# A change to a kernel

A Trainium2 kernel in raw Bass. Each change is traced through the code before it is run; then its result is given, and at the end why.

## The inputs

From the reference program:

~~~python
D_MODEL = 1024
BATCH = 1
SEQ = 1024
DEPTH = 1
GRID_W = 64
CTX_LEN = 256
N_MIXERS = 3
HY_ORDER = 2
HY_FILTER_WIDTH = 64
HY_EMB_DIM = 33
HY_INNER_MLPS = 2
HY_DECAY_TARGET = 1e-2
HY_SHORT_DECAY_PCT = 0.3
HY_LONG_DECAY_PCT = 1.5
RW_HEAD_DIM = 64
RW_HEADS = D_MODEL // RW_HEAD_DIM
RW_DECAY_LORA = max(32, int(round(1.8 * D_MODEL ** 0.5 / 32)) * 32)
RW_A_LORA = max(32, int(round(1.8 * D_MODEL ** 0.5 / 32)) * 32)
RW_GATE_LORA = max(32, int(round(0.6 * D_MODEL ** 0.8 / 32)) * 32)
RW_GN_EPS = 64e-5
FN_GROUPS = 8
FN_GROUP_DIM = D_MODEL // FN_GROUPS
N_EXPERTS = 16
EC_CAPACITY = 2
D_FF_EXPERT = 2 * D_MODEL
LN_EPS = 1e-5
ADALN_EPS = 1e-6
DEEPNORM_ALPHA = (2 * DEPTH) ** 0.25
DEEPNORM_BETA = (8 * DEPTH) ** -0.25
F32 = jnp.float32
CHUNK = 64
CONV_W = 5
POOL_WINDOWS = (2, 4, 8, 16)
POOL_DIM = D_MODEL // 4
POOL_GROUP = POOL_DIM // len(POOL_WINDOWS)
SSD_DIM = 3 * D_MODEL // 8
SSD_HEAD_DIM = 64
SSD_HEADS = SSD_DIM // SSD_HEAD_DIM
SSD_GROUPS = 2
def setup_inputs(seed=0):
    out = dict(first_inputs(seed))
    for name, value in second_inputs(seed + 1).items():
        if name != "x":
            out[name + "_2"] = value
    return out
def setup_inputs(seed=0):
    import zlib
    import numpy as np
    out = dict(_drawn_inputs(seed))
    spreads = {}
    factors = {'hy_b_in': 2.868,
     'hy_conv_b': 3.181,
     'hy_f_freq': 8.0,
     'hy_b_out': 3.708,
     'ctx_2': 4.204,
     'c_ctx_2': 6.07,
     'norm1_g_2': 3.027,
     'norm2_g_2': 5.609,
     'pool_scale_2': 7.371,
     'ssd_conv_b_2': 8.0,
     'ssd_d_2': 200.0,
     'ssd_norm_g_2': 5.367,
     'gdn_norm_g_2': 8.0}
    for name, (base, spread) in spreads.items():
        noise = np.random.default_rng([zlib.crc32(name.encode()), seed]).standard_normal(out[name].shape)
        drawn = base * np.exp(spread * noise) if base else spread * noise
        out[name] = __import__('jax').numpy.asarray(drawn.astype(out[name].dtype))
    for name, factor in factors.items():
        out[name] = (out[name] * factor).astype(out[name].dtype)
    return out
~~~

## The kernel

This version passes the check below. Parts that the changes do not touch are left out, as marked.

~~~python
import math
from collections import namedtuple
from contextlib import ExitStack
import concourse.bass as bass
import numpy as np
from concourse import mybir
F32 = mybir.dt.float32
U32 = mybir.dt.uint32
ALU = mybir.AluOpType
ACT = mybir.ActivationFunctionType
AX_X = mybir.AxisListType.X
ds = bass.ds
P = 128
# ... lines 14 to 16 left out
TT = T // P
BANK = 512
HALF = T // BANK
# ... lines 20 to 47 left out
    at = 0
# ... lines 49 to 72 left out
        self.engine, self.sem, self.base, self.n = engine, sem, 0, 0
# ... lines 74 to 77 left out
    def wait(self, n=None):
# ... lines 79 to 82 left out
MV_COLS = 4 * BANK
# ... lines 84 to 93 left out
def ada_columns(m, group, bank=COL_BANK, at=ADA_AT):
# ... lines 95 to 98 left out
def matvec(nc, m, lhs, k, w, bank=ROW_BANK):
    for j in range(4):
        last = nc.tensor.matmul(m.ps[32 * j:32 * j + 32, bank, :], lhs[:, k, :], w[:, j * BANK:(j + 1) * BANK],
                                start=(k == 0), stop=(k == KT - 1))
    return last
def rows_to_columns(nc, m, rows, group, bank=COL_BANK, at=ADA_AT):
# ... lines 105 to 110 left out
        last = nc.tensor.matmul(out, rows[:, b * P:(b + 1) * P], rhs, start=True, stop=True)
    return last
def load_input_chunk(sp, m, kind, c):
    at = kind * D + c * BANK
    sp.dma_start(m.w_in[:, c], m.dram["hy_w_in"][:, :, at:at + BANK]).then_inc((m.ahead.w0, m.ahead.w1)[c], 16)
# ... lines 116 to 124 left out
def setup_stage(nc, m):
# ... lines 126 to 132 left out
    T_BANKS, H = 6, TT // 2
    BY_ACT = KT + 6
    with (
        nc.sbuf_tensor("pos_rows", [P, TT, BANK], F32) as pos_rows,
        nc.sbuf_tensor("pos_cols", [P, BANK], F32) as pos_cols,
# ... lines 138 to 141 left out
        nc.sbuf_tensor("mod_row", [P, BANK], F32) as row,
# ... lines 143 to 149 left out
    ):
        c_at, c2_at = COLS["c"][0], COLS["c2"][0]
        mlp_ps = m.ps[:, 0, :]
        half = lambda h: slice(h * H, (h + 1) * H)
        evacuated = lambda g: (s.hT0, g + 1) if g < KT else (s.hT1, g - KT + 1) if g < BY_ACT else (s.hT0, KT + g - BY_ACT + 1)
        @block.sync
        def _(sp):
# ... lines 157 to 160 left out
            sp.dma_start(pos_cols[:], m.dram["pos"][:, 0, BANK:D]).then_inc(s.x0, 16)
            for t in range(TT):
                sp.dma_start(m.X[:, t, :], m.dram["x"][:, t, :]).then_inc(x_in[t], 16)
                sp.dma_start(pos_rows[:, t, :], m.dram["pos"][:, t, 0:BANK]).then_inc(x_in[t], 16)
# ... lines 165 to 173 left out
        def _(act):
# ... lines 175 to 188 left out
            nc.scalar.activation(rstd[:, half(0)], rstd[:, half(0)], ACT.Sqrt).then_inc(s.std, 1)
# ... lines 190 to 196 left out
            nc.scalar.activation(rstd[:, half(1)], rstd[:, half(1)], ACT.Sqrt).then_inc(s.std, 1)
            act.wait_ge(s.mod, 2)
            for g in [*range(KT), *range(BY_ACT, 2 * KT)]:
                k, h = g % KT, g // KT
                act.wait_ge(s.hT_mm, g + 1)
                nc.scalar.activation(hT[:, k, h * BANK:(h + 1) * BANK], m.ps[:, g % T_BANKS, :], ACT.Identity,
                                     bias=m.mod[:, k:k + 1], scale=m.mod[:, KT + k:KT + k + 1]).then_inc(s.hT0, 1)
        @block.tensor
        def _(pe):
            pe.wait_ge(s.params, 64)
            for layer in range(3):
# ... lines 208 to 211 left out
                for rows in (slice(0, FW), slice(FW, P)):
# ... lines 213 to 241 left out
        def _(v):
# ... lines 243 to 257 left out
            def arrive(t):
                v.wait_ge(x_in[t], 48 if t == 0 else 32)
                st.did(nc.vector.tensor_tensor(m.X[:, t, 0:BANK], m.X[:, t, 0:BANK], pos_rows[:, t, :], ALU.add))
                st.link(nc.vector.tensor_tensor(m.X[:, t, BANK:D], m.X[:, t, BANK:D], pos_cols[:], ALU.add))
                for h in range(2):
                    st.did(nc.vector.bn_stats(mom[:, t, h, :], m.X[:, t, h * BANK:(h + 1) * BANK]))
                st.wait()
                st.did(nc.vector.bn_aggr(mv[:, t, :], mom[:, t, :, :].rearrange("p a b -> p (a b)")))
            def spread(h):
                st.wait()
                nc.vector.tensor_scalar(rstd[:, half(h)], mv[:, half(h), 1], ADALN_EPS, None, ALU.add).then_inc(s.var, 1)
            def inverse(h):
                v.wait_ge(s.std, h + 1)
                st.link(nc.vector.reciprocal(rstd[:, half(h)], rstd[:, half(h)]))
# ... lines 272 to 281 left out
            nc.vector.scalar_tensor_tensor(off[:, half(0)], mv[:, half(0), 0], -1.0, rstd[:, half(0)], ALU.mult, ALU.mult).then_inc(s.inv, 1)
# ... lines 283 to 295 left out
            for g in range(KT, BY_ACT):
                k = g - KT
                v.wait_ge(s.hT_mm, g + 1)
                nc.vector.tensor_scalar(hT[:, k, BANK:T], m.ps[:, g % T_BANKS, :], m.mod[:, KT + k:KT + k + 1], m.mod[:, k:k + 1],
                                        ALU.mult, ALU.add).then_inc(s.hT1, 1)
def hyena_in_stage(nc, m):
    s = signals(nc, "in", "tables u_mm u_ready conv tr_mm staged pads bias vec mv0 mv1 mv_mm mv_row mv_col mods "
                            "w3pq gen_mm gen_read pair sums norm_mm taps", "stored0 stored1 kept0 kept1")
    with (
# ... lines 305 to 308 left out
        nc.sbuf_tensor("mod_row2", [P, BANK], F32) as mv_rows,
# ... lines 310 to 315 left out
    ):
# ... lines 317 to 360 left out
        def _(pool):
# ... lines 362 to 366 left out
            for half in stored:
                pool.wait_ge(half, KINDS * (NQ // 2) * 16)
        @block.tensor
        def _(pe):
# ... lines 371 to 394 left out
            def filter_pair(g):
# ... lines 396 to 399 left out
                for a in range(2):
                    rows = slice(a * FW, (a + 1) * FW)
# ... lines 402 to 414 left out
            for unit in range(UNITS):
# ... lines 416 to 419 left out
                for h in range(HALF):
# ... lines 421 to 423 left out
                    for k in range(KT):
                        last = nc.tensor.matmul(m.ps[:, g % 2, :], ring[:, c, k, (mt % 4) * P:(mt % 4 + 1) * P],
                                                hT[:, k, h * BANK:(h + 1) * BANK], start=(k == 0), stop=(k == KT - 1))
# ... lines 427 to 441 left out
        def _(act):
            act.wait_ge(s.pads, 2)
            for unit in range(UNITS):
# ... lines 445 to 449 left out
                for h in range(HALF):
                    g = 2 * unit + h
                    act.wait_ge(s.u_mm, g + 1)
                    nc.scalar.activation(ub[:, mt % 2, 1 + h * BANK:1 + (h + 1) * BANK], m.ps[:, g % 2, :],
# ... lines 454 to 462 left out
        def _(v):
# ... lines 464 to 556 left out
            for half in stored:
                v.wait_ge(half, KINDS * (NQ // 2) * 16)
# ... lines 559 to 572 left out
def long_conv_stage(nc, m):
# ... lines 574 to 592 left out
    ):
# ... lines 594 to 622 left out
        def _(pe):
            def sums(n, half, u, terms):
                for i, (table, src, r) in enumerate(terms):
                    for a in range(2):
                        last = nc.tensor.matmul(m.ps[:, n % RING, half * Q:(half + 1) * Q], m.dft[:, table, a, u * P:(u + 1) * P],
# ... lines 628 to 649 left out
            def back(i):
                pe.wait_ge(s.y, 2 * i + 2)
                for r in range(4):
                    if i:
                        pe.wait_ge(s.inv_read, 4 * (i - 1) + r + 1)
                    for a in range(2):
                        for u in range(U):
                            for half in range(2):
                                last = nc.tensor.matmul(m.ps[:, INV + r, a * Q:(a + 1) * Q],
                                                        m.dft[:, BACK + 2 * r + half, u, a * P:(a + 1) * P], y[:, i % 2, r, half, u, :],
                                                        start=(u == 0 and half == 0), stop=(u == U - 1 and half == 1))
# ... lines 661 to 772 left out
def load_projection(sp, m, d_w):
    for h, sem in enumerate((m.ahead.w0, m.ahead.w1)):
        sp.dma_start(m.w_out[:, :, h * BANK:(h + 1) * BANK], d_w[:, :, h * BANK:(h + 1) * BANK]).then_inc(sem, 16)
# ... lines 776 to 806 left out
def gate_row(nc, m, s, gate, out, bank, by=1.0):
# ... lines 808 to 820 left out
def mixer_out_stage(nc, m, name, deep, gate, scale, shift, d_router):
# ... lines 822 to 826 left out
    with (
# ... lines 828 to 832 left out
        nc.sbuf_tensor(f"{name}_tmp", [P, 2, BANK], F32) as tmp,
# ... lines 834 to 844 left out
        nc.sbuf_tensor(f"{name}_late_row", [P, BANK if deep else 1], F32) as late_row,
        nc.Block() as block,
    ):
        late_in = (s.late0, s.late1, s.late2, s.late3)
        LATE_SLOTS = len(GROUPS_LATE) * MV_SLOTS
        def late_slot(n):
            if n % 4 < 2:
                return late_w[:, n % 4]
            half = m.w_out[:, KT // 2 * (n % 4 - 2):KT // 2 * (n % 4 - 1), :]
            return half.rearrange("p k d -> p (k d)").rearrange("p (k n) -> p k n", n=MV_COLS)
# ... lines 855 to 911 left out
        def _(pe):
            for t in range(TT):
                if t == 1:
                    gate_pe(pe, diag)
                for h in range(2):
# ... lines 917 to 921 left out
                    for k in range(KT):
                        last = nc.tensor.matmul(m.ps[:, 2 + g % 4, :], m.mixT[:, k, t * P:(t + 1) * P],
                                                w[:, k, h * BANK:(h + 1) * BANK], start=(k == 0), stop=(k == KT - 1))
# ... lines 925 to 976 left out
            for j, src in enumerate((top, topf)):
                for g in range(GROUPS):
                    rows = slice(g * LISTS, (g + 1) * LISTS)
# ... lines 980 to 986 left out
        def _(act):
# ... lines 988 to 994 left out
            def turned(g):
                h, k = g // KT, g % KT
                act.wait_ge(s.tr_mm, g + 1)
                nc.scalar.activation(hT[:, k, h * BANK:(h + 1) * BANK], m.ps[:, 2 + g % 4, :], ACT.Identity,
# ... lines 999 to 1012 left out
            nc.scalar.activation(aff[:], aff[:], ACT.Exp).then_inc(s.sexp, 1)
# ... lines 1014 to 1021 left out
        def _(v):
# ... lines 1023 to 1031 left out
            def close(t):
                x = m.X[:, t, :]
                for h in range(2):
                    g = 2 * t + h
                    v.wait_ge(s.out_mm, g + 1)
                    nc.vector.tensor_tensor(tmp[:, h, :], m.ps[:, 2 + g % 4, :], gr[:, h * BANK:(h + 1) * BANK], ALU.mult
# ... lines 1038 to 1041 left out
                both = tmp[:].rearrange("p a b -> p (a b)")
# ... lines 1043 to 1047 left out
            def stats(t, mean_var, out, sem, eps):
                for h in range(2):
                    st.did(nc.vector.bn_stats(mom[:, t, h, :], m.X[:, t, h * BANK:(h + 1) * BANK]))
# ... lines 1051 to 1081 left out
            for g in range(KT + 1, 2 * KT, 2):
                k = g - KT
                v.wait_ge(s.tr_mm, g + 1)
                nc.vector.tensor_scalar(hT[:, k, BANK:T], m.ps[:, 2 + g % 4, :], scale[:, k:k + 1], shift[:, k:k + 1], ALU.mult, ALU.add
# ... lines 1086 to 1098 left out
            for r in range(ROUNDS):
                rows, slot = slice((r % GROUPS) * LISTS, (r % GROUPS + 1) * LISTS), r // GROUPS
                now = lists[rows, slot, :] if r else m.ps[0:LISTS, 6, :]
                st.link(nc.vector.max(top[rows, slot, :], now))
                if r + 1 < ROUNDS:
                    after = slice(((r + 1) % GROUPS) * LISTS, ((r + 1) % GROUPS + 1) * LISTS)
# ... lines 1105 to 1134 left out
def context_ahead(nc, m, s):
# ... lines 1136 to 1138 left out
    def on_vector(v):
        v.wait_ge(m.ahead.ctx, 16)
        for t in range(CT):
            for h in range(2):
                nc.vector.bn_stats(mom[:, t, h, :], ctx[:, t, h * BANK:(h + 1) * BANK]).then_inc(s.ctx_stat, 1)
# ... lines 1144 to 1159 left out
def input_weights(q):
    if q < CTX_CHUNKS_W - 1:
        return slice(q * PER_CHUNK * P, (q + 1) * PER_CHUNK * P)
    if q == CTX_CHUNKS_W - 1:
        return slice(PROJ_T * P, PROJ_W)
    c = q - CTX_CHUNKS_W
    return slice(c * PER_CHUNK * P, min((c + 1) * PER_CHUNK * P, PROJ_W))
# ... lines 1167 to 1170 left out
def experts_stage(nc, m, name, d_gate, d_up, d_down, nf, scale, shift, gate, by=1.0, before_next=False):
# ... lines 1172 to 1177 left out
    s = signals(nc, name, "wg0 wg1 wu0 wu1 wd0 wd1 xt_mm xt g_mm act u_mm hid ht_mm ht d_mm y_read diag gate_mm gate "
# ... lines 1179 to 1191 left out
    ):
        up = lambda c, kind: ring[:, c, kind, :].rearrange("p (k n) -> p k n", k=KT)
        down = lambda c: ring[:, c, 2, :].rearrange("p (j n) -> p j n", j=EW // P)
        T_BANK, Y_BANK = 4, 5
        rows_bank = lambda eu, h: (eu * nf) % 2 if h else 7
        gate_v, gate_pe, gate_act = gate_row(nc, m, s, gate, gr, Y_BANK, by)
# ... lines 1198 to 1201 left out
        def _(sp):
# ... lines 1203 to 1207 left out
            def load(turn):
# ... lines 1209 to 1212 left out
                for j in range(FU):
                    eu, fc, c = j // nf, j % nf, j % 2
                    n = turn * FU + j
                    cols = slice(fc * EW, (fc + 1) * EW)
# ... lines 1217 to 1242 left out
        def _(pool):
# ... lines 1244 to 1253 left out
            for e in range(E):
                if e + 3 < E:
                    gather(e + 3)
                pool.wait_ge(s.y_read, e + 1)
# ... lines 1258 to 1271 left out
        def _(pe):
# ... lines 1273 to 1289 left out
            def back(j, n, e, loads):
# ... lines 1291 to 1293 left out
                if fc == 0:
                    pe.wait_ge(s.y_read, e)
                for i in range(EW // P):
                    for h in range(2):
                        last = nc.tensor.matmul(m.ps[:, Y_BANK + h, :], hidT[:, c, i * P:(i + 1) * P],
                                                down(c)[:, i, h * BANK:(h + 1) * BANK],
# ... lines 1300 to 1379 left out
        def _(v):
            def leave(eu, e, done, free):
# ... lines 1382 to 1384 left out
                nc.vector.scalar_tensor_tensor(ye[:, eu, :], m.ps[:, Y_BANK:Y_BANK + 2, :].rearrange("p a b -> p (a b)"),
                                               m.gates[:, ds(e, 1)], gr[:], ALU.mult, ALU.mult).then_inc(s.y_read, 1)
# ... lines 1387 to 1455 left out
TA = T + CTX
NT = TA // P
HD = 64
SSD_W = 384
SSD_H = SSD_W // HD
SSD_G = 2
SSD_S = 128
GDN_H = 6
XBC_T, QKV_T, POOL_T, GATE_T = 7, 9, 2, 3
CONV_T = XBC_T + QKV_T
PROJ_T = CONV_T + POOL_T + GATE_T
# ... lines 1467 to 1476 left out
def mixer_in_stage(nc, m):
# ... lines 1478 to 1482 left out
    PARTS = ((0, BANK), (BANK, BANK))
# ... lines 1484 to 1497 left out
    ):
        ctx, ring = m.ctx, m.w_in2
        small, chan, sz = m.small, m.chan, m.sz
        xh = chan[:].rearrange("p i t -> p (i t)")[:, 0:TT * D].rearrange("p (t d) -> p t d", t=TT)
# ... lines 1502 to 1509 left out
        wz = ring[:, N_CHUNKS % 2, :, 0:SSD_W]
# ... lines 1511 to 1516 left out
        def _(sp):
# ... lines 1518 to 1523 left out
            sp.dma_start(m.ssd.tri[:], m.dram["tri"]).then_inc(s.ssd_in, 16)
# ... lines 1525 to 1533 left out
        def _(pool):
# ... lines 1535 to 1542 left out
            for i in [*range(XBC_T, CONV_T), *range(CONV_T + POOL_T, PROJ_T)]:
# ... lines 1544 to 1548 left out
                pool.dma_start(m.dram["chan"][i, :, 0:n], ob[:, put_of(i) % 2, 0:n]).then_inc(stored[put_of(i) % 2], 16)
            pool.wait_ge(s.kept, TT * 16)
            for half in range(2):
                pool.wait_ge(stored[half], 16 * ((PUTS + 1 - half) // 2))
        @block.tensor
        def _(pe):
# ... lines 1555 to 1596 left out
            for n in range(2 * POOL_T):
# ... lines 1598 to 1600 left out
                nc.tensor.matmul(m.ps[:, 6 + n % 2, :], pw[:, i, :], diff[:, i, h * BANK:(h + 1) * BANK], start=True, stop=True
                                 ).then_inc(s.pool_mm, 1)
            pe.wait_ge(s.wz, 16)
            for t in range(TT):
# ... lines 1605 to 1608 left out
                for k in range(KT):
                    last = nc.tensor.matmul(m.ps[:, 6 + t % 2, 0:SSD_W], hT[:, k, t * P:(t + 1) * P], wz[:, k, :],
# ... lines 1611 to 1613 left out
        def _(act):
# ... lines 1615 to 1631 left out
            def turned(n):
                h, k = n // KT, n % KT
                act.wait_ge(s.tr_mm, KT + n + 1)
                nc.scalar.activation(hT[:, k, h * BANK:(h + 1) * BANK], m.ps[:, 6 + n % 2, :], ACT.Identity,
# ... lines 1636 to 1653 left out
            def finish(i):
# ... lines 1655 to 1659 left out
                nc.scalar.activation(chan[:, i, :] if i < XBC_T else ob[:, put_of(i) % 2, :], cv[:, i % 2, :], ACT.Silu, bias=m.cols[:, b_at + i:b_at + i + 1]
# ... lines 1661 to 1688 left out
            for n in range(2 * POOL_T):
# ... lines 1690 to 1692 left out
                nc.scalar.activation(diff[:, i, h * BANK:(h + 1) * BANK], m.ps[:, 6 + n % 2, :], ACT.Copy,
                                     scale=m.cols[:, at:at + 1]).then_inc(s.pool_out, 1)
            for half in range(2):
                act.wait_ge(stored[half], 16 * ((PUTS + 1 - half) // 2))
            for t in range(TT):
                act.wait_ge(s.z_mm, t + 1)
                nc.scalar.activation(sz[:, t, :], m.ps[:, 6 + t % 2, 0:SSD_W], ACT.Silu).then_inc(s.z_read, 1)
        @block.vector
        def _(v):
# ... lines 1702 to 1706 left out
            def squares(t, x):
                for h in range(2):
                    st.did(nc.vector.bn_stats(mom[:, h, :], x[:, h * BANK:(h + 1) * BANK]))
# ... lines 1710 to 1713 left out
            def arrive(t):
                v.wait_ge(arrived[t], 16)
                for h in range(2):
                    st.did(nc.vector.bn_stats(fmom[:, h, :], m.X[:, t, h * BANK:(h + 1) * BANK]))
# ... lines 1718 to 1762 left out
            L, body = POOL_L, slice(POOL_EDGE, POOL_EDGE + T)
# ... lines 1764 to 1780 left out
def ssd_prep_stage(nc, m, t):
    s = signals(nc, "ssdp", "tr_mm tr_read dt_mm raw e u ln la cum_mm "
                            "cum_read xdt xend st_mm st vec")
    with (
# ... lines 1785 to 1792 left out
        nc.sbuf_tensor("x_to_end", [P, 2, SSD_W], F32) as xend,
        nc.Block() as block,
    ):
# ... lines 1796 to 1801 left out
        def _(pe):
# ... lines 1803 to 1806 left out
            for i in range(NT):
                if i >= 2:
                    pe.wait_ge(s.tr_read, 2 * (i - 1))
                for j in range(5):
                    bank = 2 * (i % 2) + j // 3
                    last = nc.tensor.transpose(m.ps[:, bank, (j % 3) * P:(j % 3 + 1) * P], t.chan[:, j, i * P:(i + 1) * P], m.ident[:])
                last.then_inc(s.tr_mm, 1)
            pe.wait_ge(s.la, 1)
            for j in range(5):
                last = nc.tensor.matmul(cum[:, j * P:j * P + NC], t.tri[:, j, :] if j < 4 else m.ones[:],
                                        t.la[:].rearrange("p a b -> p (a b)"), start=True, stop=True)
            last.then_inc(s.cum_mm, 1)
            for n, (k, d) in enumerate(steps):
# ... lines 1820 to 1824 left out
                for g in range(SSD_G):
                    w = SSD_W // SSD_G
# ... lines 1827 to 1830 left out
        def _(act):
            nc.scalar.activation(rows[:, 1, :], rows[:, 1, :], ACT.Exp).then_inc(s.raw, 1)
            act.wait_ge(s.e, 1)
            nc.scalar.activation(e[:], e[:], ACT.Exp).then_inc(s.raw, 1)
            act.wait_ge(s.u, 1)
            nc.scalar.activation(l[:], u[:], ACT.Ln).then_inc(s.ln, 1)
            for i in range(NT):
                act.wait_ge(s.tr_mm, i + 1)
                nc.scalar.copy(t.xtm[:, i, :], m.ps[:, 2 * (i % 2), 0:SSD_W]).then_inc(s.tr_read, 1)
                nc.scalar.copy(t.btm[:, i, :, :], m.ps[:, 2 * (i % 2) + 1, 0:SSD_G * P].rearrange("p (g s) -> p g s", g=SSD_G)
                               ).then_inc(s.tr_read, 1)
            act.wait_ge(s.cum_mm, 1)
            c = lambda j: cum[:, j * P:j * P + NC].rearrange("p (i d h) -> p i d h", d=2, h=SSD_H)
            dh = lambda x, d: x[:].rearrange("p i (d h) -> p i d h", d=2)[:, :, d, :]
            for d in range(2):
                nc.scalar.activation(dh(t.eac, d), c(2 * d)[:, :, d, :], ACT.Exp)
                nc.scalar.activation(dh(eafter, d), c(2 * d + 1)[:, :, d, :], ACT.Exp)
            nc.scalar.activation(etot[:].rearrange("p i (d h) -> p i d h", d=2), c(4), ACT.Exp).then_inc(s.cum_read, 1)
        @block.vector
        def _(v):
            st = Steps(v, s.vec)
            v.wait_ge(s.dt_mm, 1)
            v.wait_ge(s.raw, 1)
            raw = m.ps[:, 6, 0:NC].rearrange("p (i c) -> p i c", i=NT)
            wide = lambda r: r.unsqueeze(1).broadcast_to([P, NT, 2 * SSD_H])
            st.link(nc.vector.tensor_tensor(x[:], raw, wide(rows[:, 0, :]), ALU.add))
            st.link(nc.vector.tensor_scalar(dt[:], x[:], -1.0, None, ALU.mult))
            nc.vector.tensor_tensor(e[:], x[:], dt[:], ALU.min).then_inc(s.e, 1)
            v.wait_ge(s.e, 1)
            st.link(nc.vector.tensor_scalar(dt[:], x[:], 0.0, None, ALU.max))
            v.wait_ge(s.raw, 2)
            nc.vector.tensor_scalar(u[:], e[:], 1.0, None, ALU.add).then_inc(s.u, 1)
            v.wait_ge(s.u, 1)
            st.link(nc.vector.tensor_scalar(x[:], u[:], 1.0, None, ALU.subtract))
            st.link(nc.vector.tensor_tensor(e[:], e[:], x[:], ALU.subtract))
            v.wait_ge(s.ln, 1)
            st.link(nc.vector.reciprocal(u[:], u[:]))
            st.link(nc.vector.tensor_tensor(e[:], e[:], u[:], ALU.mult))
            st.link(nc.vector.tensor_tensor(l[:], l[:], e[:], ALU.add))
            st.link(nc.vector.tensor_tensor(dt[:], dt[:], l[:], ALU.add))
            st.link(nc.vector.tensor_tensor(x[:], dt[:], wide(rows[:, 1, :]), ALU.mult))
            nc.vector.tensor_scalar(t.la[:], x[:], -1.0, None, ALU.mult).then_inc(s.la, 1)
            heads = lambda r: r.rearrange("p (h c) -> p h c", c=HD)
            wide_h = lambda r: r.unsqueeze(2).broadcast_to([P, SSD_H, HD])
            v.wait_ge(s.tr_read, 2 * NT)
            v.wait_ge(s.cum_read, 1)
            st.did(nc.vector.memset(t.state[:, :, 0, :], 0.0))
            st.link(nc.vector.tensor_tensor(dtend[:], dt[:], eafter[:], ALU.mult))
            def scaled(n):
                k, d = steps[n]
                i = order[d][k]
                if n >= 2:
                    v.wait_ge(s.st_mm, n - 1)
                nc.vector.tensor_tensor(heads(xend[:, n % 2, :]), heads(t.xtm[:, i, :]),
                                        wide_h(dtend[:, i, d * SSD_H:(d + 1) * SSD_H]), ALU.mult).then_inc(s.xend, 1)
            def carried(n):
                k, d = steps[n]
                i = order[d][k]
                out = t.state[:, d, k + 1, :]
                st.link(nc.vector.tensor_tensor(heads(out), heads(t.state[:, d, k, :]),
                                                wide_h(etot[:, i, d * SSD_H:(d + 1) * SSD_H]), ALU.mult))
                v.wait_ge(s.st_mm, n + 1)
                nc.vector.tensor_tensor(out, out, m.ps[:, n % 2, 0:SSD_W], ALU.add).then_inc(s.st, 1)
                v.wait_ge(s.st, n + 1)
            for n in range(len(steps)):
                scaled(n)
                if n:
                    carried(n - 1)
            carried(len(steps) - 1)
        @block.gpsimd
        def _(pool):
            pool.wait_ge(s.tr_read, 2 * NT)
            pool.wait_ge(s.la, 1)
            for i in range(TT):
                for d in range(2):
                    nc.gpsimd.tensor_tensor(t.xdt[:, i, d, :].rearrange("p (h c) -> p h c", c=HD),
                                            t.xtm[:, i, :].rearrange("p (h c) -> p h c", c=HD),
                                            dt[:, i, d * SSD_H:(d + 1) * SSD_H].unsqueeze(2).broadcast_to([P, SSD_H, HD]), ALU.mult
                                            ).then_inc(s.xdt, 1)
def ssd_stage(nc, m, t):
    s = signals(nc, "ssd", "lau g_mm pair_mm e mm y_mm y_read yn tr_mm out gm int_mm var std vec")
    with (
        nc.sbuf_tensor("decay_terms", [P, 2, SSD_H, P], F32) as lau,
        nc.sbuf_tensor("gram_masked", [P, 2, SSD_G, P], F32) as gm,
        nc.sbuf_tensor("decay", [P, 2, SSD_H, P], F32) as seg,
        nc.sbuf_tensor("y", [P, 2, SSD_W], F32) as y,
        nc.sbuf_tensor("y_tmp", [P, 2, SSD_W], F32) as tmp,
        nc.sbuf_tensor("y_mom", [P, 6], F32) as mom,
        nc.sbuf_tensor("y_mv", [P, 2, 2], F32) as mv,
        nc.sbuf_tensor("y_rstd", [P, 2], F32) as rstd,
# ... lines 1921 to 1926 stand in the diff
            for n in range(2 * TT):
                i, d = n // 2, n % 2
                if n >= 2:
                    pool.wait_ge(s.pair_mm, n - 1)
                nc.gpsimd.tensor_tensor(lau[:, d], t.tri[:, REACH[d], :].unsqueeze(1).broadcast_to([P, SSD_H, P]),
                                        t.la[:, i, d * SSD_H:(d + 1) * SSD_H].unsqueeze(2).broadcast_to([P, SSD_H, P]),
                                        ALU.mult).then_inc(s.lau, 1)
        def turned(pe, i):
            pe.wait_ge(s.yn, i + 1)
            if i:
                pe.wait_ge(s.out, i)
            for j in range(3):
                last = nc.tensor.transpose(m.ps[:, 6, j * P:(j + 1) * P], y[:, i % 2, j * P:(j + 1) * P], m.ident[:])
            last.then_inc(s.tr_mm, 1)
        @block.tensor
        def _(pe):
# ... lines 1943 to 1961 stand in the diff
                for d in range(2):
                    for g in range(SSD_G):
                        w = SSD_W // SSD_G
# ... lines 1965 to 1971 stand in the diff
                pe.wait_ge(s.mm, 2 * i + 2)
                for h in range(SSD_H):
                    for d in range(2):
# ... lines 1975 to 1980 stand in the diff
        @block.scalar
        def _(act):
            def finish(i):
                act.wait_ge(s.tr_mm, i + 1)
                nc.scalar.copy(m.mixT[:, POOL_T:POOL_T + 3, i * P:(i + 1) * P],
                               m.ps[:, 6, 0:SSD_W].rearrange("p (j c) -> p j c", c=P)).then_inc(s.out, 1)
            for n in range(2 * TT):
                i, d = n // 2, n % 2
# ... lines 1989 to 1995 stand in the diff
                if d == 1 and i:
                    finish(i - 1)
            j = (TT - 1) % 2
            act.wait_ge(s.var, TT)
            nc.scalar.activation(rstd[:, j:j + 1], rstd[:, j:j + 1], ACT.Sqrt).then_inc(s.std, 1)
            finish(TT - 1)
        @block.vector
        def _(v):
            st = Steps(v, s.vec)
            heads = lambda r: r.rearrange("p (h c) -> p h c", c=HD)
            wide_h = lambda r: r.unsqueeze(2).broadcast_to([P, SSD_H, HD])
# ... lines 2007 to 2013 stand in the diff
                v.wait_ge(s.e, n + 1)
                v.wait_ge(s.gm, n + 1)
                sg = seg[:, d].rearrange("p (g h) i -> p g h i", g=SSD_G)
                nc.vector.tensor_tensor(sg, sg, gm[:, d].unsqueeze(2).broadcast_to([P, SSD_G, SSD_H // SSD_G, P]), ALU.mult
                                        ).then_inc(s.mm, 1)
            def joined(i):
                b = i % 2
                yy = y[:, b, :]
                v.wait_ge(s.int_mm, i + 1)
                for d in range(2):
                    st.did(nc.vector.tensor_tensor(heads(tmp[:, d, :]), heads(m.ps[:, 4 + d, 0:SSD_W]),
                                                   wide_h(t.eac[:, i, d * SSD_H:(d + 1) * SSD_H]), ALU.mult))
                st.wait()
                st.link(nc.vector.tensor_tensor(tmp[:, 0, :], tmp[:, 0, :], tmp[:, 1, :], ALU.add))
                st.link(nc.vector.tensor_tensor(tmp[:, 1, :], t.xtm[:, i, :], t.rows[:, 0, :], ALU.mult))
                st.link(nc.vector.tensor_tensor(tmp[:, 0, :], tmp[:, 0, :], tmp[:, 1, :], ALU.add))
                v.wait_ge(s.y_mm, i + 1)
                if i >= 2:
                    v.wait_ge(s.tr_mm, i - 1)
                nc.vector.tensor_tensor(yy, tmp[:, 0, :], m.ps[:, 3, 0:SSD_W], ALU.add).then_inc(s.y_read, 1)
                v.wait_ge(s.y_read, i + 1)
                st.link(nc.vector.tensor_tensor(yy, yy, t.sz[:, i, :], ALU.mult))
                st.link(nc.vector.bn_stats(mom[:], yy))
                st.link(nc.vector.bn_aggr(mv[:, b, :], mom[:]))
                st.link(nc.vector.scalar_tensor_tensor(mv[:, b, 1:2], mv[:, b, 0:1], mv[:, b, 0:1], mv[:, b, 1:2], ALU.mult, ALU.add))
                nc.vector.tensor_scalar(rstd[:, b:b + 1], mv[:, b, 1:2], RMS_EPS, None, ALU.add).then_inc(s.var, 1)
            def normed(i):
                b = i % 2
                v.wait_ge(s.std, i + 1)
                st.link(nc.vector.reciprocal(rstd[:, b:b + 1], rstd[:, b:b + 1]))
                nc.vector.scalar_tensor_tensor(y[:, b, :], y[:, b, :], rstd[:, b:b + 1], t.rows[:, 1, :], ALU.mult, ALU.mult
                                               ).then_inc(s.yn, 1)
            for i in range(TT):
                masked(2 * i)
                weighted(2 * i)
                masked(2 * i + 1)
                weighted(2 * i + 1)
                if i:
                    normed(i - 1)
                joined(i)
            normed(TT - 1)
def mixer_ssd(nc, m):
    t = m.ssd
    t.chan, t.sz = m.chan, m.sz
    with (
        nc.sbuf_tensor("ssd_x", [P, NT, SSD_W], F32) as t.xtm,
        nc.sbuf_tensor("ssd_b", [P, NT, SSD_G, SSD_S], F32) as t.btm,
        nc.sbuf_tensor("ssd_xdt", [P, TT, 2, SSD_W], F32) as t.xdt,
        nc.sbuf_tensor("ssd_state", [P, 2, NT, SSD_W], F32) as t.state,
        nc.sbuf_tensor("ssd_la", [P, NT, 2 * SSD_H], F32) as t.la,
        nc.sbuf_tensor("ssd_eac", [P, NT, 2 * SSD_H], F32) as t.eac,
    ):
        ssd_prep_stage(nc, m, t)
        ssd_stage(nc, m, t)
CHUNK = 64
PAIRS = GDN_H // 2
TP = T + 2 * CTX
NP_ = TP // CHUNK
CTX_CHUNKS = CTX // CHUNK
LAT_CHUNKS = T // CHUNK
LEVELS = 6
N_SCAL = 5
G_STEP, BETA, FROM_START, TO_END, WHOLE = range(N_SCAL)
TRI_LE, TRI_GT, TRI_GE, TRI_LT, ONES, LEVEL_MASKS = range(6)
EYE = LEVEL_MASKS + 2 * LEVELS
N_TABLES = EYE + 1
HALVES = (slice(0, CHUNK), slice(CHUNK, P))
L2_EPS = 1e-6
Q_SCALE = float(HD) ** -0.5
def gdn_prep_stage(nc, m, t):
    spent = list(m.signals)
    s = signals(nc, "gdnp", "qk0 qk1 qk2 qk3 qk4 qk5 v_in steps_in tables eps sq ss_mm logs rlen unit raw_mm raw e u ln beta g cum_mm exps v_mm v_read vec")
    qk_in = (s.qk0, s.qk1, s.qk2, s.qk3, s.qk4, s.qk5)
    BANKS = TP // BANK
    NS = NP_ * 2 * PAIRS
    N_RAW = 4 * GDN_H // 2
    N_V = NP_ // 2
    parts = ((0, T, CTX), (CTX, 0, T), (CTX + T, T, CTX))
    with (
        nc.sbuf_tensor("gdn_v", [P, PAIRS, TP], F32) as vc,
        nc.sbuf_tensor("gdn_steps", [P, 2, 2 * PAIRS], F32) as steps,
        nc.sbuf_tensor("gdn_eps", [P, 2], F32) as eps,
        nc.sbuf_tensor("squares", [P, 2, TP], F32) as sq,
        nc.sbuf_tensor("inverse_lengths", [P, 2, TP], F32) as rlen,
        nc.sbuf_tensor("g_x", [P, NP_, 2, PAIRS], F32) as x,
        nc.sbuf_tensor("g_e", [P, NP_, 2, PAIRS], F32) as e,
        nc.sbuf_tensor("g_u", [P, NP_, 2, PAIRS], F32) as u,
        nc.sbuf_tensor("g_l", [P, NP_, 2, PAIRS], F32) as l,
        nc.sbuf_tensor("g_b", [P, NP_, 2, PAIRS], F32) as b,
        nc.sbuf_tensor("g_step", [P, NP_, 2, PAIRS], F32) as g,
        nc.Block() as block,
    ):
        @block.gpsimd
        def _(pool):
            for sem in spent:
                pool.sem_clear(sem)
        @block.sync
        def _(sp):
            for i in range(2 * PAIRS):
                for to, at, n in parts:
                    sp.dma_start(t.qk[:, i, to:to + n], m.dram["chan"][XBC_T + i, :, at:at + n]).then_inc(qk_in[i], 16)
            for to, at, n in parts:
                sp.dma_start(vc[:, :, to:to + n], m.dram["chan"][XBC_T + 6:CONV_T, :, at:at + n].rearrange("i p t -> p i t")
                             ).then_inc(s.v_in, 16)
        @block.scalar
        def _(act):
# ... lines 2120 to 2122 left out
            nc.scalar.activation(steps[:, 1, :], steps[:, 1, :], ACT.Exp).then_inc(s.raw, 1)
            act.wait_ge(s.e, 1)
            nc.scalar.activation(e[:], e[:], ACT.Exp).then_inc(s.raw, 1)
# ... lines 2126 to 2130 left out
            for d in range(2):
                nc.scalar.activation(put(d, FROM_START), part(6, d, d), ACT.Exp)
                nc.scalar.activation(put(d, TO_END), part(7, d, d), ACT.Exp)
                nc.scalar.activation(put(d, WHOLE), part(6, 2, d), ACT.Exp).then_inc(s.exps, 1)
# ... lines 2135 to 2138 left out
            for i in range(2 * PAIRS):
# ... lines 2140 to 2142 left out
                for h in range(BANKS):
                    n = i * BANKS + h
                    act.wait_ge(s.ss_mm, n + 1)
                    nc.scalar.activation(rlen[:, i % 2, h * BANK:(h + 1) * BANK], m.ps[:, n % 4, :], ACT.Ln,
# ... lines 2147 to 2149 left out
                nc.scalar.activation(rlen[:, i % 2, :], rlen[:, i % 2, :], ACT.Exp, scale=-0.5).then_inc(s.rlen, 1)
        @block.tensor
        def _(pe):
            for c in range(NP_):
                at = next(at + c * CHUNK - to for to, at, n in parts if to <= c * CHUNK < to + n)
                for half in range(2):
                    last = nc.tensor.matmul(m.ps[half * CHUNK:(half + 1) * CHUNK, 6, c * N_RAW:(c + 1) * N_RAW],
                                            m.small[32:SMALL, at:at + CHUNK], m.ident[32:SMALL, 32 + half:SMALL:2],
# ... lines 2158 to 2167 left out
            for i in range(2 * PAIRS):
                pe.wait_ge(s.sq, i + 1)
                for h in range(BANKS):
# ... lines 2171 to 2173 left out
                    for rows in HALVES:
                        last = nc.tensor.matmul(m.ps[rows, n % 4, :], t.tab[rows, ONES, :],
                                                sq[rows, i % 2, h * BANK:(h + 1) * BANK], start=True, stop=True)
                    last.then_inc(s.ss_mm, 1)
            pe.wait_ge(s.v_in, 48)
            for n in range(N_V):
                if n >= 2:
                    pe.wait_ge(s.v_read, n - 1)
                for j in range(2 * PAIRS):
                    c, p = 2 * n + j // PAIRS, j % PAIRS
                    for half in range(2):
                        rows = slice(half * CHUNK, (half + 1) * CHUNK)
                        last = nc.tensor.matmul(m.ps[rows, 4 + n % 2, j * HD:(j + 1) * HD], vc[rows, p, c * CHUNK:(c + 1) * CHUNK],
# ... lines 2187 to 2189 left out
        def _(v):
# ... lines 2191 to 2229 left out
            for n in range(N_V):
                v.wait_ge(s.v_mm, n + 1)
                nc.vector.tensor_copy(t.vst[:, 2 * n:2 * n + 2].rearrange("p c k x -> p (c k x)"), m.ps[:, 4 + n % 2, 0:2 * PAIRS * HD]
# ... lines 2233 to 2237 left out
    def at(self, k, j=0):
# ... lines 2239 to 2241 left out
def gdn_stage(nc, m, t):
# ... lines 2243 to 2252 left out
    with (
# ... lines 2254 to 2263 left out
        nc.sbuf_tensor("v_rest", [P, 2, PAIRS, HD], F32) as r,
        nc.sbuf_tensor("v_new", [P, 2, PAIRS, HD], F32) as vn,
        nc.sbuf_tensor("o_state", [P, 2, PAIRS, HD], F32) as o1,
        nc.sbuf_tensor("s_decayed", [P, 2, PAIRS, HD], F32) as sg,
        nc.Block() as block,
    ):
        NV = PAIRS * HD
        bank = lambda d, j, at=0: m.ps[:, 4 * d + j, at:at + NV].rearrange("p (k c) -> p k c", k=PAIRS)
        tokens = lambda n, d: slice(n.chunk(d) * CHUNK, (n.chunk(d) + 1) * CHUNK)
# ... lines 2273 to 2283 left out
        def _(pe):
# ... lines 2285 to 2289 left out
            def decays(n):
                for d in LANES:
                    L = lanes[d]
                    pe.wait_ge(L.ug, n.at(1, 1))
                    if n.c:
                        pe.wait_ge(L.ke, n.at(1))
                    for rows in HALVES:
                        last = nc.tensor.matmul(m.ps[rows, 4 * d + 3, 0:NV], t.tab[rows, LOWER[d][1], :],
                                                ug[rows, d].rearrange("p k c -> p (k c)"), start=True, stop=True)
                    last.then_inc(L.ea_mm, 1)
# ... lines 2300 to 2366 left out
            decays(Step(0))
# ... lines 2368 to 2370 left out
            for c in range(N_STEPS + 1):
# ... lines 2372 to 2381 left out
                if after:
                    decays(after)
# ... lines 2384 to 2411 left out
        def _(act):
            def pair_decays(n):
                for d in LANES:
# ... lines 2415 to 2418 left out
                    nc.scalar.activation(e[:, d], front(d), ACT.Exp).then_inc(L.e, 1)
# ... lines 2420 to 2634 left out
def gdn_out_stage(nc, m, t):
# ... lines 2636 to 2639 left out
    with (
        nc.sbuf_tensor("gdn_gate", [P, PAIRS, T], F32) as gate,
        nc.sbuf_tensor("o_squares", [P, LAT_CHUNKS, PAIRS, HD], F32) as sq,
        nc.sbuf_tensor("o_rstd", [P, N], F32) as rstd,
        nc.Block() as block,
    ):
        rows = t.out[:].rearrange("p c k x -> p (c k) x")
        of_part = lambda h: slice(h * NC * PAIRS, (h + 1) * NC * PAIRS)
        @block.sync
        def _(sp):
            sp.dma_start(gate[:], m.dram["chan"][CONV_T + POOL_T:PROJ_T, :, 0:T].rearrange("i p t -> p i t")).then_inc(s.gate, 16)
# ... lines 2651 to 2658 left out
        def _(pe):
            for h in range(PARTS):
                pe.wait_ge(s.normed, h + 1)
                for p in range(PAIRS):
                    for c in range(NC):
                        for half in HALVES:
                            last = nc.tensor.matmul(m.ps[half, 2 * p + h, c * CHUNK:(c + 1) * CHUNK], t.out[half, h * NC + c, p, :],
                                                    t.tab[half, EYE, :], start=True, stop=True)
                    last.then_inc(s.tr_mm, 1)
        @block.vector
        def _(v):
            st = Steps(v, s.vec)
            def mean_square(h):
                v.wait_ge(s.sq, h + 1)
                st.link(nc.vector.tensor_reduce(rstd[:, of_part(h)], sq[:].rearrange("p c k x -> p (c k) x")[:, of_part(h)], AX_X, ALU.add))
                nc.vector.tensor_scalar(rstd[:, of_part(h)], rstd[:, of_part(h)], 1.0 / HD, RMS_EPS, ALU.mult, ALU.add).then_inc(s.ms, 1)
            def scaled(h):
                v.wait_ge(s.std, h + 1)
                st.link(nc.vector.reciprocal(rstd[:, of_part(h)], rstd[:, of_part(h)]))
                nc.vector.tensor_tensor(rows[:, of_part(h)], rows[:, of_part(h)],
                                        rstd[:, of_part(h)].unsqueeze(2).broadcast_to([P, NC * PAIRS, HD]), ALU.mult).then_inc(s.normed, 1)
# ... lines 2680 to 2691 left out
def mixer_gdn(nc, m):
    t = Things()
    with (
        nc.sbuf_tensor("gdn_scal", [P, NP_, 2, N_SCAL, PAIRS], F32) as t.scal,
        nc.sbuf_tensor("gdn_tab", [P, N_TABLES, CHUNK], F32) as t.tab,
        nc.sbuf_tensor("gdn_out", [P, LAT_CHUNKS, PAIRS, HD], F32) as t.out,
        nc.sbuf_tensor("gdn_state", [P, 2, PAIRS, HD], F32) as t.state,
    ):
        with (
            nc.sbuf_tensor("gdn_qk", [P, 2 * PAIRS, TP], F32) as t.qk,
            nc.sbuf_tensor("gdn_vst", [P, NP_, PAIRS, HD], F32) as t.vst,
# ... lines 2703 to 2707 left out
def constant_tables():
# ... lines 2709 to 2734 left out
    tri = np.stack([k <= j, k > j, k >= j, k < j]).transpose(1, 0, 2)
# ... lines 2736 to 2742 left out
    return {
        "gdn_tables": gdn.transpose(1, 0, 2), "tri": tri, "pool_inv": pool_inv, "pos": pos.reshape(TT, P, D).transpose(1, 0, 2), "features": features, "window": by_q,
# ... lines 2745 to 2775 left out
def layout(a):
# ... lines 2777 to 2804 left out
    def half_rows(x):
        return np.repeat(x, HD, 0)
    out["ssd_steps"] = np.stack([a["ssd_dt_bias_2"][0].reshape(-1), a["ssd_a_log_2"][0].reshape(-1)])
    out["ssd_rows"] = np.stack([np.repeat(a["ssd_d_2"][0], HD), a["ssd_norm_g_2"][0]])
    pw = np.zeros((2, P, P), np.float32)
    for g in range(4):
        at = (g % 2) * 64
# ... lines 2812 to 2815 left out
    for name in ("tri", "pool_inv", "gdn_tables"):
# ... lines 2817 to 2822 left out
def two_block_kernel(nc, dram):
    m = Things()
    m.dram, m.signals = dram, OPEN_SIGNALS
    part = lambda j, c=None: slice(j * KT, (j + 1) * KT)
    by_expert = lambda w: w.rearrange("e (k p) n -> e p k n", p=P)
    m.ps = nc.alloc_psum_tensor("banks", [P, 8, BANK], F32)
# ... lines 2829 to 2832 left out
    m.dram["chan"] = nc.dram_tensor("d_chan", [PROJ_T, P, TA], F32).ap()
    m.dram["small"] = nc.dram_tensor("d_small", [SMALL, TA], F32).ap()
    m.dram["z"] = nc.dram_tensor("d_z", [P, TT, SSD_W], F32).ap()
# ... lines 2836 to 2845 left out
    ):
# ... lines 2847 to 2850 left out
        ):
            with (
# ... lines 2853 to 2855 left out
                nc.sbuf_tensor("w_in_ring", [P, 2, KT, BANK], F32) as m.w_in,
# ... lines 2857 to 2863 left out
        with ExitStack() as later:
# ... lines 2865 to 2877 left out
            ):
                experts_stage(nc, m, "moe1", by_expert(m.dram["wg"]), by_expert(m.dram["wu"]), by_expert(m.dram["wd"]), 4, m.mod[:, part(4)], m.mod[:, part(3)], m.mod[:, part(5)], 1.0 / ALPHA, True)
                m.small = later.enter_context(nc.sbuf_tensor("small_out", [SMALL, TA], F32))
                m.chan = mixing.enter_context(nc.sbuf_tensor("ssd_chan", [P, XBC_T, TA], F32))
                m.ssd = Things()
                m.ssd.rows = mixing.enter_context(nc.sbuf_tensor("ssd_rows", [P, 2, SSD_W], F32))
                m.ssd.tri = mixing.enter_context(nc.sbuf_tensor("ssd_tri", [P, 4, P], F32))
                m.ssd.steps = mixing.enter_context(nc.sbuf_tensor("dt_rows", [P, 2, 2 * SSD_H], F32))
                m.sz = m.X[:, 5:TT, :].rearrange("p t d -> p (t d)").rearrange("p (t w) -> p t w", w=SSD_W)
# ... lines 2887 to 2906 left out
~~~

## The check

Each version is built for the chip and then run in the instruction-level simulator with its race detector on. The run must end, and the outputs must be finite and agree with the reference within bounds. A version can fail by a data race, a semaphore race, a deadlock, NaN or inf, wrong values, a read of memory that it has not written, or a refusal by the build. The simulator fills memory that was never written with NaN and refuses most reads of bytes that still belong to an earlier tile.

## Change 1, to the kernel above

~~~diff
--- before.py
+++ after.py
@@ -1921,6 +1921,8 @@
         nc.Block() as block,
     ):
         REACH, FROM = (0, 2), (1, 3)
+        DECAY = (slice(0, 2), slice(2, 8, 5))
+        gram = m.ps[:, 4:6, SSD_W:BANK]
         step_of = lambda d, i: 2 + (i if d == 0 else TT - 1 - i)
         @block.gpsimd
         def _(pool):
@@ -1943,19 +1945,20 @@
             def decays(n):
                 i, d = n // 2, n % 2
                 pe.wait_ge(s.lau, n + 1)
-                if n:
-                    pe.wait_ge(s.e, n)
+                if n >= 2:
+                    pe.wait_ge(s.e, n - 1)
                 for h in range(2):
-                    last = nc.tensor.matmul(m.ps[:, h, 0:SSD_W], t.tri[:, FROM[d], :],
+                    last = nc.tensor.matmul(m.ps[:, DECAY[n % 2], 0:SSD_W][:, h], t.tri[:, FROM[d], :],
                                             lau[:, d, 3 * h:3 * h + 3, :].rearrange("p a b -> p (a b)"), start=True, stop=True)
                 last.then_inc(s.pair_mm, 1)
             decays(0)
+            decays(1)
             for i in range(TT):
                 at = slice(i * P, (i + 1) * P)
                 if i:
                     pe.wait_ge(s.gm, 2 * i)
                 for g in range(SSD_G):
-                    last = nc.tensor.matmul(m.ps[:, 2, g * P:(g + 1) * P], t.chan[:, 3 + g, at], t.chan[:, 5 + g, at], start=True, stop=True)
+                    last = nc.tensor.matmul(gram[:, g], t.chan[:, 3 + g, at], t.chan[:, 5 + g, at], start=True, stop=True)
                 last.then_inc(s.g_mm, 1)
                 if i:
                     pe.wait_ge(s.y_read, i)
@@ -1965,7 +1968,6 @@
                         last = nc.tensor.matmul(m.ps[:, 4 + d, g * w:(g + 1) * w], t.chan[:, 5 + g, at],
                                                 t.state[:, d, step_of(d, i), g * w:(g + 1) * w], start=True, stop=True)
                 last.then_inc(s.int_mm, 1)
-                decays(2 * i + 1)
                 pe.wait_ge(s.mm, 2 * i + 1)
                 if i + 1 < TT:
                     decays(2 * i + 2)
@@ -1975,6 +1977,8 @@
                         last = nc.tensor.matmul(m.ps[:, 3, h * HD:(h + 1) * HD], seg[:, d, h, :], t.xdt[:, i, d, h * HD:(h + 1) * HD],
                                                 start=(d == 0), stop=(d == 1))
                 last.then_inc(s.y_mm, 1)
+                if i + 1 < TT:
+                    decays(2 * i + 3)
                 if i:
                     turned(pe, i - 1)
             turned(pe, TT - 1)
@@ -1989,7 +1993,7 @@
                 act.wait_ge(s.pair_mm, n + 1)
                 if i:
                     act.wait_ge(s.y_mm, i)
-                nc.scalar.activation(seg[:, d].rearrange("p (g h) i -> p g (h i)", g=2), m.ps[:, 0:2, 0:SSD_W], ACT.Exp).then_inc(s.e, 1)
+                nc.scalar.activation(seg[:, d].rearrange("p (g h) i -> p g (h i)", g=2), m.ps[:, DECAY[d], 0:SSD_W], ACT.Exp).then_inc(s.e, 1)
                 if d == 0 and i:
                     act.wait_ge(s.var, i)
                     nc.scalar.activation(rstd[:, (i - 1) % 2:(i - 1) % 2 + 1], rstd[:, (i - 1) % 2:(i - 1) % 2 + 1], ACT.Sqrt).then_inc(s.std, 1)
@@ -2007,7 +2011,7 @@
             def masked(n):
                 i, d = n // 2, n % 2
                 v.wait_ge(s.g_mm, i + 1)
-                nc.vector.tensor_tensor(gm[:, d], m.ps[:, 2, 0:SSD_G * P].rearrange("p (g i) -> p g i", g=SSD_G),
+                nc.vector.tensor_tensor(gm[:, d], gram,
                                         t.tri[:, REACH[d], :].unsqueeze(1).broadcast_to([P, SSD_G, P]), ALU.mult).then_inc(s.gm, 1)
             def weighted(n):
                 i, d = n // 2, n % 2
~~~

### Trace

1. The hunks in order.
 - Names: `DECAY = (slice(0, 2), slice(2, 8, 5))` gives bank pairs {0,1} and {2,7}; `gram` is banks 4 and 5, columns 384 to 511.
 - `decays`: the wait on `s.e` becomes `n - 1` from n = 2, and the output goes to pair `DECAY[n % 2]`.
 - `decays(1)` is added before the loop.
 - The gram matmuls move from bank 2 to `gram[:, g]`, which is bank 4 + g.
 - `decays(2 * i + 1)` is removed after `int_mm`; `decays(2 * i + 3)` is added after `y_mm`.
 - The ScalarE Exp reads `DECAY[d]`.
 - `masked` reads `gram`.

2. Operand shapes. `m.ps` is [128, 8, 512]. `slice(2, 8, 5)` selects 2 and 7, so `DECAY[1]` is [128, 2, 384] with a bank step of 2560 elements, a step along the partition that fits 16 bits. Each matmul output is one bank, 384 columns. `gram` is [128, 2, 128], the shape of `gm[:, d]` and of the broadcast `tri` operand. VectorE has one PSUM input there. No operand is illegal.

3. Trips of `decays`. The order on PE is 0, 1, then for i = 0: 2, 3; i = 3: 8, 9; i = 6: 14, 15; i = 7: none. That is 0 to 15 once each, so `pair_mm >= n + 1` in ScalarE still names the right turn. For n = 2, pair {0,1} was last read by Exp(0), which makes `s.e` 1, and the wait is `s.e >= 1`. For n = 9, pair {2,7} was last read by Exp(7), which makes `s.e` 8, and the wait is 8. For n = 15 it is 14, from Exp(13). The reuse is closed by `pe.wait_ge(s.e, n - 1)`.

4. Are `lau` and `seg` still safe? GpSimd refills `lau[:, d]` at n after `pair_mm >= n - 1`, meaning decays(n - 2) is complete; that is the last reader of that slot. ScalarE rewrites `seg[:, d]` for token tile i after `y_mm >= i`, so the y matmuls of i - 1 have read it. Both close on those waits.

5. Can the longer lookahead deadlock? At i = 0, PE issues decays(2) after `mm >= 1`, with `e >= 1` already needed by `mm`. It then waits `mm >= 2`, issues y, and decays(3) waits `e >= 2`, which `mm >= 2` implies. At i = 3, decays(9) waits `e >= 8`, and `mm >= 8` implies it. `turned(2)` follows and waits `yn >= 3`: VectorE `normed(2)` needs `std >= 3`, set by ScalarE in its turn n = 6 after `var >= 3`. `joined(2)` gives that, and it needs only `y_mm >= 3`, already issued. ScalarE `finish(2)` comes after Exp(7), and Exp(7) does not need `turned(2)`. At i = 7 no decays remain. No cycle.

6. What about the gram's own columns? The gram of i + 1 waits `gm >= 2 * (i + 1)`, so both `masked` reads of tile i are finished before columns 384 to 511 are rewritten. The intermediate matmuls write columns `g * w` to `(g + 1) * w` with w = 192, so 0 to 383. The bytes do not overlap.

7. Do `start=True` matmuls in banks 4 and 5 spoil the gram? The Trainium skill's PSUM page says a first matmul clears written bits over the whole bank but not the data. The gram and intermediate groups are each a single `start=True, stop=True` matmul, and nothing accumulates in those banks. Values survive.

8. Is the bank shared by two engines at one time? Banks 4 and 5 now have two tenants. At i = 0, PE issues gram 0 into bank 4 and gram 1 into bank 5, and `g_mm` becomes 1. The next PE instructions are four matmuls into `m.ps[:, 4 + d, ...]`; the only wait between is `if i: pe.wait_ge(s.y_read, i)`, skipped at i = 0. VectorE's first instruction, `masked(0)`, waits only `g_mm >= 1` and then reads `gram`, banks 4 and 5 on all 128 partitions. Nothing orders that read against the four writes: PE does not wait for `gm` before them, and `masked` does not wait for `int_mm`. Both become ready at the same increment.

9. Does disjointness by column help? The Trainium skill's PSUM page says a TensorE write and a VectorE read in one bank and quadrant at the same time collide even at disjoint columns, are not arbitrated, and give wrong reads with a `PSUM_COLLISION` error. It asks for guards by bank and quadrant. The outputs and reads here cover all four quadrants. The suspicion stands.

10. Did the previous form have this overlap? There `masked` read bank 2, the intermediate matmuls wrote banks 4 and 5, and the Exp read banks 0 and 1. Each bank had one use, and every reuse was waited for. The overlap in step 8 is therefore new.

11. Later trips. At i = 3, the wait `y_read >= 3` before the intermediate matmuls orders them after `joined(2)`, not after `masked(6)`. VectorE runs `joined(2)` and then `masked(6)`, which can start as PE writes banks 4 and 5. A second overlap exists: PE passes `turned(i - 1)` once `yn >= i` and issues the gram of i + 1 after only `gm >= 2 * (i + 1)`, while VectorE, just past `normed(i - 1)`, runs `joined(i)` and reads columns 0 to 383 of banks 4 and 5. At i = 7 no later gram follows, so only the first overlap remains.

12. Remaining banks. Bank 3 is y, written after `mm >= 2 * i + 2` as before; its earlier read in `joined` is covered by `y_read >= i`. Bank 6 is the transpose, guarded by `out`. Bank 7 is otherwise unused within this stage's printed lines. The new bank pairs add no conflict with them.

13. Weighing. Semaphore counts, decay double buffering, shapes and values close. The open fault is the bank sharing of step 8, met at the first tile and repeated on every tile, with step 11's second overlap behind it. Bytes are disjoint, so a detector that compares addresses only would stay silent; that is the main way to a pass. Because bank conflicts count as races, the forecast is a PSUM conflict between the VectorE `gram` read and the PE writes to banks 4 and 5.

Verdict before the run: it fails with a data race (chance of passing: 33 in 100).

### Result

The version failed with a data race.

~~~text
PsumBankConflict: PSUM bank conflict (core 0): DVE READ(banks) and the earlier PE WRITE(banks) both use PSUM bank 4, partitions 0-31, and nothing orders them: the earlier instruction is PE instruction #4822 and engine DVE is only synchronized with PE instructions through #4820.
Prior Instruction I-9652 :  PE Matmult out=[dt.float32@banks_set+2240:[[4096, 128], [1, 192]]] in=[dt.float32@ssd_state_set+960:[[7680, 128], [1, 192]], dt.float32@ssd_chan_set+7680:[[8960, 128], [1, 128]]] start_tensor_calc=True stop_tensor_calc=True tile_size=(128, 128) tile_position=(0, 0) 
Current Instruction I-10001 : DVE TensorTensor wait:S[ssd_g_mm]>=1 out=[dt.float32@gram_masked_set:[[512, 128], [1, 256]]] in=[dt.float32@banks_set+2432:[[4096, 128], [512, 2], [1, 128]], dt.float32@ssd_tri_set:[[512, 128], [0, 2], [1, 128]]] op=AluOpType.mult  update:S[ssd_gm]++1
~~~

## Trying a fix

Step 8 found it: PE #4822 writes `banks+2240`, bank 4, columns 192 to 383; `masked(0)` reads from `banks+2432`, column 384, after only `ssd_g_mm>=1`, which covers PE through #4820. The repair is to order both overlaps, step 11's `joined` included, through `gm` and `y_read`.

~~~diff
--- before.py
+++ after.py
@@ -1957,10 +1957,9 @@
                 at = slice(i * P, (i + 1) * P)
                 if i:
-                    pe.wait_ge(s.gm, 2 * i)
+                    pe.wait_ge(s.y_read, i)
                 for g in range(SSD_G):
                     last = nc.tensor.matmul(gram[:, g], t.chan[:, 3 + g, at], t.chan[:, 5 + g, at], start=True, stop=True)
                 last.then_inc(s.g_mm, 1)
-                if i:
-                    pe.wait_ge(s.y_read, i)
+                pe.wait_ge(s.gm, 2 * i + 2)
                 for d in range(2):
                     for g in range(SSD_G):
~~~

Both `masked` reads now precede the intermediate writes, and `joined(i - 1)` precedes gram i. The new `gm` wait needs `weighted(2 * i)`, whose Exp uses decays already issued; `y_read >= i` needs only y matmuls already issued. No cycle appears. The old gram wait is implied by the previous trip. The remaining risk is a hidden conflict on banks 2 and 7, above all if their strided read were taken as the whole span 2 to 7. Chance of passing: 88 in 100.

The patched version passed the check.

The run confirms that the two waits satisfy the checker; the patched version was not run on a chip. The patch cures the fault and keeps the decay double buffering. It gives up the overlap of the intermediate matmuls with `weighted(2 * i)` and `masked(2 * i + 1)`, and of gram i with `joined(i - 1)`. The feared span conflict on banks 2 and 7 did not appear. One sentence before the run was false: `y_read >= i` does not need only y matmuls. `joined(i - 1)` also waits `int_mm >= i` and, from i = 3, `tr_mm >= i - 2`, and from i = 2 `normed(i - 2)` ahead of it waits `std >= i - 1`. The PE work behind these waits is already issued, so there is still no cycle. No run tested the moved `y_read` wait alone.

## Why change 1 failed

The deciding rule is the one in the Trainium skill's PSUM page: two engines may not use one bank and quadrant at the same time, even at disjoint columns. Before the change these lines were protected by placement. The gram had bank 2 to itself, so neither the intermediate matmuls nor `joined` could meet it, and its own reuse waited on `gm`. The page reports wrong reads and `PSUM_COLLISION` when such accesses coincide, so a run of the failing version on the chip could give wrong values too (not run).

The trace in hindsight. Step 8 decided it, and step 9 supplied the bank and quadrant rule. False in step 8: "Both become ready at the same increment"; at i = 0 the PE writes wait on no semaphore and simply follow the gram matmuls in PE's order. False in step 5: "it needs only `y_mm >= 3`"; `joined(2)` also waits `int_mm >= 3` and `tr_mm >= 1`, and both are already issued by PE, so the conclusion stands. The result settles step 13's doubt: the checker works by bank, not by address alone. Step 11's second overlap, the gram of i + 1 against `joined(i)`, was not reported; the patched version closes it by waiting `y_read >= i` before gram i.

To carry over. When a change moves a PSUM result into spare columns of a bank that already has a tenant, check every access of one tenant against every access of the other by a different engine in the same quadrant for an ordering wait, however disjoint the columns.
